# A change to a kernel

A Trainium2 kernel in raw Bass. Each change is traced through the code before it is run; then its result is given, and at the end why.

## The inputs

From the reference program:

~~~python
D_MODEL = 1024
BATCH = 1
SEQ = 512
DEPTH = 1
GRID_W = 64
N_MEM = 256
EPS = 1e-6
Q_BLOCK = 128
NA_HEADS = 8
NA_HEAD_DIM = 64
NA_WIN_R = 8
NA_WIN_C = 16
MLA_HEADS = 8
MLA_NOPE = 64
MLA_ROPE = 32
MLA_V = 64
MLA_Q_RANK = 384
MLA_KV_RANK = 256
ROPE_BASE = 10000.0
MEM_HEADS = 4
MEM_HEAD_DIM = 128
N_EXPERTS = 16
EC_FACTOR = 2
EXPERT_FF = 1024
NA_W = NA_HEADS * NA_HEAD_DIM
MLA_W = MLA_HEADS * MLA_V
MEM_W = MEM_HEADS * MEM_HEAD_DIM
N_BRANCH = 3
IN_SIZES = [NA_W, NA_W, NA_W, MLA_Q_RANK, MLA_KV_RANK, MLA_ROPE, MEM_W, N_BRANCH * D_MODEL]
IN_COLS = int(sum(IN_SIZES))
IN_SPLITS = [int(v) for v in np.cumsum(IN_SIZES)[:-1]]
kernel_name = 'hybrid_na_mla_mem_ec_block'
_drawn_inputs = setup_inputs
def setup_inputs(seed: int = 0) -> dict:
    key = jax.random.key(seed)
    ks = jax.random.split(key, 24)
    L = DEPTH
    nrm = lambda k, shape: jax.random.normal(k, shape, jnp.float32)
    w = lambda k, shape, fan_in: nrm(k, shape) * (fan_in ** -0.5)
    gain = lambda k, shape: 1.0 + 0.05 * nrm(k, shape)
    return {
        'x': nrm(ks[0], (BATCH, SEQ, D_MODEL)),
        'mem': nrm(ks[1], (BATCH, N_MEM, D_MODEL)),
        'g_mix': gain(ks[2], (L, D_MODEL)),
        'w_in': w(ks[3], (L, D_MODEL, IN_COLS), D_MODEL),
        'na_rpb': 0.1 * nrm(ks[4], (L, NA_HEADS, 2 * NA_WIN_R - 1, 2 * NA_WIN_C - 1)),
        'mla_q_norm': gain(ks[5], (L, MLA_Q_RANK)),
        'w_mla_uq': w(ks[6], (L, MLA_Q_RANK, MLA_HEADS * (MLA_NOPE + MLA_ROPE)), MLA_Q_RANK),
        'mla_kv_norm': gain(ks[7], (L, MLA_KV_RANK)),
        'w_mla_ukv': w(ks[8], (L, MLA_KV_RANK, MLA_HEADS * (MLA_NOPE + MLA_V)), MLA_KV_RANK),
        'g_mem': gain(ks[9], (L, D_MODEL)),
        'w_mem_kv': w(ks[10], (L, D_MODEL, 2 * MEM_W), D_MODEL),
        'w_o_na': w(ks[11], (L, NA_W, D_MODEL), NA_W),
        'w_o_mla': w(ks[12], (L, MLA_W, D_MODEL), MLA_W),
        'w_o_mem': w(ks[13], (L, MEM_W, D_MODEL), MEM_W),
        'w_out': w(ks[14], (L, D_MODEL, D_MODEL), D_MODEL),
        'g_ffn': gain(ks[15], (L, D_MODEL)),
        'w_router': w(ks[16], (L, D_MODEL, N_EXPERTS), D_MODEL),
        'b_router': 0.01 * nrm(ks[17], (L, N_EXPERTS)),
        'w_gate': w(ks[18], (L, N_EXPERTS, D_MODEL, EXPERT_FF), D_MODEL),
        'w_up': w(ks[19], (L, N_EXPERTS, D_MODEL, EXPERT_FF), D_MODEL),
        'w_down': w(ks[20], (L, N_EXPERTS, EXPERT_FF, D_MODEL), EXPERT_FF),
        'g_final': gain(ks[21], (D_MODEL,)),
    }
def setup_inputs(seed=0):
    import zlib
    import numpy as np
    out = dict(_drawn_inputs(seed))
    spreads = {}
    factors = {'g_mix': 3.988,
     'na_rpb': 4.811,
     'mla_q_norm': 8.0,
     'mla_kv_norm': 8.0,
     'g_mem': 7.014,
     'b_router': 64.0,
     'g_ffn': 8.0}
    for name, (base, spread) in spreads.items():
        noise = np.random.default_rng([zlib.crc32(name.encode()), seed]).standard_normal(out[name].shape)
        drawn = base * np.exp(spread * noise) if base else spread * noise
        out[name] = __import__('jax').numpy.asarray(drawn.astype(out[name].dtype))
    for name, factor in factors.items():
        out[name] = (out[name] * factor).astype(out[name].dtype)
    return out
~~~

## The kernel

This version passes the check below. Parts that the changes do not touch are left out, as marked.

~~~python
from contextlib import ExitStack
import numpy as np
import concourse.bass as bass
from concourse import mybir
F32 = mybir.dt.float32
F32R = mybir.dt.float32r
U32 = mybir.dt.uint32
ACT = mybir.ActivationFunctionType
ALU = mybir.AluOpType
AX = mybir.AxisListType
P = 128
D = 1024
S = 512
GRID_W = 64
ROWS = S // GRID_W
N_MEM = 256
EPS = 1e-6
NA_HEADS, NA_DIM = 8, 64
WIN_R, WIN_C = 8, 16
MLA_HEADS, NOPE, ROPE, MLA_V = 8, 64, 32, 64
Q_RANK, KV_RANK = 384, 256
ROPE_BASE = 10000.0
MEM_HEADS, MEM_DIM = 4, 128
N_EXP, FF = 16, 1024
CAP = 2 * S // N_EXP
NA_W = NA_HEADS * NA_DIM
MEM_W = MEM_HEADS * MEM_DIM
MLA_QK = NOPE + ROPE
KB = D // P
TB = S // P
MB = N_MEM // P
PAIRS = N_EXP // 2
HALF = D // 2
C_Q, C_K, C_V = 0, NA_W, 2 * NA_W
C_CQ = 3 * NA_W
C_CKV = C_CQ + Q_RANK
C_KR = C_CKV + KV_RANK
C_QM = C_KR + ROPE
C_GATE = C_QM + MEM_W
MASKED = -1.0e30
QUARTERS = 4
NORM_PARTS = 8
LOWEST = -3.0e38
G_MIX, G_MEM, G_Q, G_KV, G_FFN = 0, KB, 2 * KB, 2 * KB + 3, 2 * KB + 5
GAIN_ROWS = 3 * KB + 5
COLS_PER_TILE = P // ROWS
RPB_R, RPB_C = 2 * WIN_R - 1, 2 * WIN_C - 1
TOEP_U = 3 * COLS_PER_TILE
RPB_PITCH, RPB_PAD = 64, 16
RPB_BUF = ROWS * NA_HEADS * ROWS * RPB_PITCH
SLOT_FIRST, SLOT_PREV, SLOT_MID, SLOT_NEXT, SLOT_LAST = range(5)
SLOTS = [(SLOT_FIRST, 0, True, False), (SLOT_PREV, -1, True, False), (SLOT_MID, 0, True, True),
         (SLOT_NEXT, 1, False, True), (SLOT_LAST, 0, False, True)]
def key_tiles(qb):
    return list(range(max(qb - 1, 0), min(qb + 1, TB - 1) + 1))
def table_slots(qb):
    if qb == 0:
        return SLOT_FIRST, SLOT_NEXT - SLOT_FIRST, 2
    if qb == TB - 1:
        return SLOT_PREV, SLOT_LAST - SLOT_PREV, 2
    return SLOT_PREV, 1, 3
def plan():
    jobs, steps = [], []
    def job(src, c0, n, kb):
        jobs.append((src, c0, n, kb))
        return len(jobs) - 1
    def tile(kind, args, j=None):
        steps.append(("tile", kind, args, j, 0))
    def pieces(kind, args, j, n_k, n):
        cuts = list(range(0, n_k, n))
        return ([[("part", kind, args, j, k, k + n)] for k in cuts[:-1]]
                + [[("tile", kind, args, j, cuts[-1])]])
    def weave(phase, numbers, fillers):
        n = 0
        for i, u in enumerate(numbers):
            steps.append(("unit", u, phase))
            end = len(fillers) * (i + 1) // len(numbers)
            for f in fillers[n:end]:
                steps.extend(f)
            n = end
    steps += [("rms", "mem"), ("split", 0, 0, QUARTERS)]
    for kb in range(KB):
        tile("memT", (kb,))
    steps += [("split", 1, 0, QUARTERS), ("rms", "x")]
    for c in range(2):
        j = job("mem_kv", 256 * c, 256, KB)
        for i in range(2):
            tile("kmem", (2 * c + i, i), j)
        steps.append(("end", j))
    for c in range(2):
        j = job("mem_kv", MEM_W + 256 * c, 256, KB)
        for m in range(MB):
            tile("vmem", (m, c), j)
            for kb in range(2):
                tile("nT", (2 * (MB * c + m) + kb,))
        steps.append(("end", j))
    for kind, c0 in (("qna", C_Q), ("kna", C_K)):
        for c in range(2):
            j = job("in", c0 + 256 * c, 256, KB)
            for i in range(2):
                tile(kind, (2 * c + i, i), j)
            steps.append(("end", j))
    for c in range(2):
        j = job("in", C_V + 256 * c, 256, KB)
        for t in range(TB):
            tile("vna", (t, c), j)
        steps.append(("end", j))
    na, mem, mla = (FIRST_UNIT[b] for b in ("na", "mem", "mla"))
    woven = []
    for kind, c0, i0, n in (("cq", C_CQ, 0, 1), ("cq", C_CQ + P, 1, 2), ("ckv", C_CKV, 0, 2)):
        j = job("in", c0, P * n, KB)
        for i in range(n):
            if (kind, i) == ("ckv", 1):
                woven.append([("tile", "ssq", ("q",), None, 0)])
                norm_q = len(woven) + 1
            woven += pieces(kind, (i0 + i, i), j, KB, 2)
        woven[-1].append(("end", j))
    j = job("in", C_KR - NOPE, MLA_QK, KB)
    woven += pieces("kpe", (), j, KB, 2)
    woven[-1].append(("end", j))
    woven.append([("tile", "ssq", ("kv",), None, 0)])
    norm_kv = len(woven) + 1
    j = job("in", C_QM, 256, KB)
    for i in range(2):
        woven += pieces("qmem", (i, i), j, KB, 2)
    woven[-1].append(("end", j))
    for n in range(NORM_PARTS + 3):
        woven[norm_q + n // 2].append(("norm", "q", n))
    for n in range(NORM_PARTS + 2):
        woven[norm_kv + n // 2].append(("norm", "kv", n))
    weave(0, range(na, mem), woven)
    j = job("in", C_QM + 256, 256, KB)
    woven = []
    for i in range(2):
        woven += pieces("qmem", (2 + i, i), j, KB, 2)
    woven[-1].append(("end", j))
    weave(0, range(mem, mem + TB), woven)
    weave(0, range(mem + TB, mla), [[("rope_load",)], [], [("rotate_key",)], []])
    j = job("uq", 0, 4 * MLA_QK, Q_RANK // P)
    j_kv = job("ukv", 0, 1024, KV_RANK // P)
    weave(0, range(mla, mla + DRAIN), [[("latent", 0, 3)]] + [[("tile", "uq", (i, i), j, 0)] for i in range(3)] + [[]])
    steps.append(("latent", 3, 5))
    tile("uq", (3, 3), j)
    steps.append(("end", j))
    j = job("uq", 4 * MLA_QK, 4 * MLA_QK, Q_RANK // P)
    for i in range(3):
        tile("uk", (i,), j_kv)
    for i in range(4):
        tile("uq", (4 + i, i), j)
        tile("uk", (3 + i,), j_kv)
    tile("uk", (7,), j_kv)
    woven = [[("tile", "vmla", (t,), j_kv, 0)] for t in range(TB)]
    woven[-1] += [("end", j_kv), ("end", j)]
    weave(1, range(mla, mla + COPY_LAG), woven)
    weave(1, range(mla + COPY_LAG, len(UNITS) + DRAIN), [])
    for n, (br, wo) in enumerate(((0, "o_na"), (2, "o_mem"), (1, "o_mla"))):
        for half in range(2):
            j = job(wo, 512 * half, 512, 4)
            for i in range(4):
                tile("o", (br, i), j)
            steps.append(("end", j))
            for c in range(2):
                j = job("in", C_GATE + br * D + 512 * half + 256 * c, 256, KB)
                for i in range(2):
                    tile("gate", (n, 4 * half + 2 * c + i, i), j)
                steps.append(("end", j))
    for c in range(4):
        j = job("out", 256 * c, 256, KB)
        for t in range(TB):
            tile("out", (t, c), j)
        steps.append(("end", j))
        for kb in range(2 * c - 4, 2 * c - 2):
            if kb >= 0:
                steps.append(("route", kb))
        for kb in range(2 * c - 2, 2 * c):
            if kb >= 0:
                steps.append(("turn_h", kb))
    for kb in (4, 5):
        steps.append(("route", kb))
    for kb in (6, 7):
        steps.append(("turn_h", kb))
    for kb in (6, 7):
        steps.append(("route", kb))
    ordered, queued = [], []
    for n, st in enumerate(steps):
        if st[0] == "end":
            ordered += queued
            queued = []
            if st[1] + 2 < len(jobs):
                if any(later[0] == "unit" for later in steps[n + 1:n + 3]):
                    queued = [("split", st[1] + 2, q, q + 1) for q in range(QUARTERS)]
                else:
                    ordered.append(("split", st[1] + 2, 0, QUARTERS))
            continue
        if queued and (st[0] == "latent" or st[0] in ("tile", "part") and st[3] == queued[0][1]):
            ordered += queued
            queued = []
        ordered.append(st)
        if queued and st[0] == "unit":
            ordered.append(queued.pop(0))
    steps = ordered
    return jobs, steps
def units_of(branch):
    if branch == "mem":
        return [(branch, g, qb, None) for g in range(2) for qb in range(TB)]
    return [(branch, g, qb, hp) for g in range(4) for qb in range(TB) for hp in range(2)]
UNITS, FIRST_UNIT, GROUPS = [], {}, []
for _br in ("na", "mem", "mla"):
    FIRST_UNIT[_br] = len(UNITS)
    UNITS += units_of(_br)
    _n = 4 if _br == "mem" else 8
    GROUPS += [(_br, g, u, u + _n) for g, u in enumerate(range(FIRST_UNIT[_br], len(UNITS), _n))]
NORM_LAG, TURN_LAG, COPY_LAG, VALUE_LAG, OUT_LAG = 1, 2, 3, 4, 5
DRAIN = OUT_LAG
PHASES = [(0, FIRST_UNIT["mla"]), (FIRST_UNIT["mla"], len(UNITS))]
def unit_at(step, lag=0):
    _, i, phase = step
    first, end = PHASES[phase]
    return i - lag if first <= i - lag < end else None
def group_ending(step, lag):
    u = unit_at(step, lag)
    return next((n for n, g in enumerate(GROUPS) if u is not None and g[3] - 1 == u), None)
def copier(u):
    return int(u % 4 == 3)
def copies_until(u, which):
    return sum(copier(v) == which for v in range(u))
def group_of(u):
    return next(n for n, g in enumerate(GROUPS) if g[2] <= u < g[3])
def width_of(branch, qb):
    return P * len(key_tiles(qb)) if branch == "na" else S
def build(nc, ins, out):
    jobs, steps = plan()
    n_jobs = len(jobs)
    acc_of, part_acc, y_acc, bank_of = {}, {}, {}, {}
    n_acc = 0
    banks = [0, 1, 2]
    open_tile, open_y = None, None
    for n, st in enumerate(steps):
        if st[0] in ("tile", "part"):
            if st[4] == 0:
                open_tile = (banks.pop(0), [])
            open_tile[1].append(n)
            if st[0] == "tile":
                acc_of[n] = n_acc
                part_acc.update((m, n_acc) for m in open_tile[1])
                bank_of[n_acc] = open_tile[0]
                banks.append(open_tile[0])
                n_acc += 1
        elif st[0] == "unit" and unit_at(st, VALUE_LAG) is not None:
            u = unit_at(st, VALUE_LAG)
            br, _, qb, hp = UNITS[u]
            if br == "mem":
                if qb == TB - 1:
                    y_acc[group_of(u)] = n_acc
# ... lines 255 to 267 left out
    def uses_until(b, n):
        return sum(bank_of[a] == b for a in range(n))
    acc_at = {}
    for n, st in enumerate(steps):
        if st[0] == "tile":
            acc_at[(st[1],) + st[2]] = acc_of[n]
    job_end = {st[3]: acc_of[n] + 1 for n, st in enumerate(steps) if st[0] == "tile" and st[3] is not None}
    last_gate = max(a for k, a in acc_at.items() if k[0] == "gate")
    n_phase = [y_acc[5] + 2, y_acc[9] + 1]
    with ExitStack() as ctx:
        base = -(-nc.sbuf_base // 64) * 64
        def at(name, shape, off, dt=F32):
            return nc.alloc_sbuf_tensor_at(name, shape, dt, offset=base + off)
        K = 1024
# ... lines 282 to 308 left out
        ckv_lo = at("ckv_lo", [P, 2, S], 184 * K, F32R)
        q_mla = at("q_mla", [MLA_QK, MLA_HEADS, S], 120 * K)
        k_mla = at("k_mla", [MLA_QK, MLA_HEADS, S], 140 * K)
        v_mla = at("v_mla", [P, TB, MLA_HEADS * MLA_V], 112 * K)
        rope_cs = at("rope_cs", [MLA_QK, 2, S], 136 * K)
        probs = [at(f"probs{i}", [P, S], (200 + 2 * i) * K) for i in range(3)]
        square = [at(f"square{i}", [P, S], (148 + 2 * i) * K) for i in range(3)]
        rope_a = at("rope_a", [MLA_QK, S], 112 * K)
        rope_b = at("rope_b", [MLA_QK, S], 114 * K)
        y_hi, y_lo = {}, {}
        for g in range(4):
# ... lines 320 to 337 left out
        R = 176 * K
# ... lines 339 to 361 left out
        SM = 206 * K
# ... lines 363 to 373 left out
        bank = [ctx.enter_context(nc.psum_tensor(f"bank{i}", [P, 512], F32)) for i in range(8)]
        ACC, SC, TR = bank[0:3], bank[3:6], bank[6:8]
        rpb_rows = nc.dram_tensor("rpb_rows", (ROWS, NA_HEADS * ROWS, RPB_PITCH), F32, kind="Internal").ap()
        hn_rows = nc.dram_tensor("hn_rows", (S, D), F32, kind="Internal").ap()
        def sem(name):
            return ctx.enter_context(nc.semaphore(name))
        gains_in, rpb_zeroed, rpb_in, toep_in = (sem(x) for x in ("gains_in", "rpb_zeroed", "rpb_in", "toep_in"))
        mem_in = [sem(f"mem_in{m}") for m in range(MB)]
        x_in = [sem(f"x_in{t}") for t in range(TB)]
        rope_in, bias_in, resid_in, route_in = (sem(x) for x in ("rope_in", "bias_in", "resid_in", "route_in"))
        raw_in = [sem(f"raw_in{i}") for i in range(2)]
        w_hi_ready, w_lo_ready = sem("w_hi_ready"), sem("w_lo_ready")
# ... lines 386 to 391 left out
        sq_ready, latent_hi = sem("sq_ready"), sem("latent_hi")
        latent_ready, rope_ready, kpe_spread = sem("latent_ready"), sem("rope_ready"), sem("kpe_spread")
        score_done, max_done, exp_done, p_ready, t_done = (sem(x) for x in ("score_done", "max_done", "exp_done", "p_ready", "t_done"))
        pt_done = [sem("pt_done_act"), sem("pt_done_dve")]
        silu_ready, gate_used, merged_hi, merged_lo = sem("silu_ready"), sem("gate_used"), sem("merged_hi"), sem("merged_lo")
        dve_seq = sem("dve_seq")
# ... lines 398 to 408 left out
        fin_g_in, fin_sq, fin_root, fin_inv, fin_ready, out_done = (sem(x) for x in ("fin_g_in", "fin_sq", "fin_root", "fin_inv", "fin_ready", "out_done"))
        w_src = {"in": ins["w_in"][0], "mem_kv": ins["w_mem_kv"][0], "uq": ins["w_mla_uq"][0],
                 "ukv": ins["w_mla_ukv"][0], "o_na": ins["w_o_na"][0], "o_mla": ins["w_o_mla"][0],
                 "o_mem": ins["w_o_mem"][0], "out": ins["w_out"][0]}
# ... lines 413 to 415 left out
        def job_shape(j):
            return jobs[j][3], jobs[j][2]
        def w_view(t, j):
            kb, n = job_shape(j)
            return t[:, 0:kb * n].rearrange("p (k n) -> p k n", k=kb)
        def wait_read(eng, n):
            for b in range(3):
                if uses_until(b, n) > 0:
                    eng.wait_ge(acc_free[b], uses_until(b, n))
        def wait_tile_read(eng, a):
            eng.wait_ge(acc_free[bank_of[a]], use_of[a] + 1)
        def wait_acc_bank(eng, a):
            if use_of[a] > 0:
                eng.wait_ge(acc_free[bank_of[a]], use_of[a])
        def quarters(j, q, end):
            n = jobs[j][2] * jobs[j][3] // QUARTERS
            return slice(n * q, n * end)
        def y_part(parts, br, g, hp):
            return parts[{"na": 0, "mla": 1, "mem": 2}[br], 2 * g + hp if br == "mem" else g]
        def probs_out(eng, u, which):
            br, _, qb, hp = UNITS[u]
            g = group_of(u)
            eng.wait_ge(t_done, u + 1)
            first = next(v for v in range(GROUPS[g][2], GROUPS[g][3]) if copier(v) == which)
            if u == first and GROUPS[g][:2] == ("mla", 0):
                eng.wait_ge(acc_done, acc_at["vmla", TB - 1] + 1)
            elif u == first and g >= 2:
                eng.wait_ge(acc_done, y_acc[g - 2] + (2 if GROUPS[g - 2][0] == "mem" else 1))
            buf = probs_t[g % 2]
            cols = slice(P * qb, P * qb + P)
            if br == "mem":
                dst = buf[:, :, 0:2, cols]
                src = TR[u % 2][:].rearrange("p (a b n) -> p a b n", a=2, b=2)
# ... lines 449 to 456 left out
        def tok_banks(t):
            return (bank[2], bank[3]) if t % 2 == 0 else (bank[6], bank[7])
        block = ctx.enter_context(nc.Block())
        @block.sync
        def _(sp):
            def load_job(j):
                src, c0, n, kb = jobs[j]
                if j >= 2:
                    sp.wait_ge(w_lo_ready, QUARTERS * (j - 1))
                sp.dma_start(w_view(w_raw[j % 2], j),
                             w_src[src][:, c0:c0 + n].rearrange("(k p) n -> p k n", p=P)).then_inc(raw_in[j % 2], 16)
            for m in range(MB):
                sp.dma_start(mem_tok[:, m, :], ins["mem"][0, P * m:P * m + P, :]).then_inc(mem_in[m], 16)
            load_job(0)
            for row, name, n in ((G_MIX, "g_mix", KB), (G_MEM, "g_mem", KB), (G_Q, "mla_q_norm", 3),
# ... lines 472 to 499 left out
            def load_gate_up(e, i, c):
                src = ins[("w_gate", "w_up")[c // 2]][0, e, (c % 2) * 512:(c % 2 + 1) * 512, :]
                sp.dma_start(gu_w[i][c][:], src.rearrange("(k p) n -> p k n", p=P)).then_inc(gu_in[i][c], 16)
            def load_down(e, c):
                src = ins["w_down"][0, e, c * 512:(c + 1) * 512, :]
                sp.dma_start(down_w[c][:], src.rearrange("(k p) n -> p k n", p=P)).then_inc(down_in[c], 16)
# ... lines 506 to 519 left out
            def next_gate_up(j, i, m):
                sp.wait_ge(chunk_used, 6 * j + (3 * i - 5 + m))
                load_gate_up(2 * j + i, i, 2 * m)
                sp.wait_ge((gate_mm, up_mm)[m], 2 * j + (i - 1))
                load_gate_up(2 * j + i, i, 2 * m + 1)
            def next_down(j, i):
                sp.wait_ge(chunk_used, 6 * j + 3 * i)
                load_down(2 * j + i, 0)
                sp.wait_ge(down_mm, 2 * j + i)
                load_down(2 * j + i, 1)
# ... lines 530 to 550 left out
        def _(pool):
# ... lines 552 to 578 left out
            pool.wait_ge(rope_ready, 1)
            pool.wait_ge(exp_done, FIRST_UNIT["mla"])
            pool.wait_ge(acc_done, n_phase[0])
            for h in range(MLA_HEADS):
                pool.tensor_copy(k_mla[NOPE:MLA_QK, h, :], k_pe[NOPE:MLA_QK, :]).then_inc(kpe_spread, 1)
            pool.wait_ge(gate_used, 3 * KB)
            pool.iota(tok_int[:], pattern=[[1, S]], base=0, channel_multiplier=0).then_inc(pool_seq, 1)
# ... lines 586 to 595 left out
        def _(act):
            def split_hi(j, q, end):
                if q == 0:
                    act.wait_ge(raw_in[j % 2], 16 * (j // 2 + 1))
                    if j >= 2:
                        act.wait_ge(acc_done, job_end[j - 2])
                part = quarters(j, q, end)
                act.activation(w_hi[j % 2][:, part], w_raw[j % 2][:, part], ACT.Copy).then_inc(w_hi_ready, end - q)
            def root_table(n):
                act.activation(stat[:, 61 + n:62 + n], eps_col[:], ACT.Sqrt)
            def rms(which):
                tok, loaded, s0, cnt = (mem_tok, mem_in, 0, MB) if which == "mem" else (x_tok, x_in, MB, TB)
                for t in range(cnt):
                    act.wait_ge(loaded[t], 16)
                    if s0 + t > 0:
                        act.wait_ge(sumsq_done, s0 + t)
                    act.activation(junk[:], tok[:, t, :], ACT.Square, accum_out=stat[:, s0 + t:s0 + t + 1]).then_inc(sumsq_done, 1)
                act.wait_ge(sumsq_done, s0 + cnt)
                act.activation(stat[:, 8 + s0:8 + s0 + cnt], stat[:, s0:s0 + cnt], ACT.Sqrt, scale=1.0 / D, bias=eps_col[:]).then_inc(root_done, 1)
            act.wait_ge(const_ready, 2)
            root_table(0)
            act.wait_ge(zeros_ready, 1)
            act.dma_start(rpb_rows.rearrange("a b n -> (a b n)").rearrange("(p n) -> p n", p=P), rpb_zeros[:]).then_inc(rpb_zeroed, 16)
            n_hi = n_copy = n_out = n_gate = 0
            n_units = 0
            for n, st in enumerate(steps):
                if st[0] == "split":
                    split_hi(*st[1:])
                    continue
                if st[0] == "rms":
                    rms(st[1])
                    continue
                if st[0] == "rope_load":
                    act.wait_ge(max_done, FIRST_UNIT["mem"])
                    act.dma_start(rope_cs[NOPE:MLA_QK, 0, :], ins["rope_cos"]).then_inc(rope_in, 16)
                    act.dma_start(rope_cs[NOPE:MLA_QK, 1, :], ins["rope_sin"]).then_inc(rope_in, 16)
                    continue
                if st[0] == "latent":
                    act.wait_ge(latent_ready, 5)
                    act.wait_ge(acc_done, y_acc[4] + 2 if st[1] == 0 else n_phase[0])
                    for i in range(st[1], st[2]):
                        dst, src = (cq_hi[:, i, :], c_q[:, i, :]) if i < 3 else (ckv_hi[:, i - 3, :], c_kv[:, i - 3, :])
                        act.activation(dst, src, ACT.Copy).then_inc(latent_hi, 1)
                    continue
                if st[0] in ("route", "part", "rotate_key", "norm"):
                    continue
                if st[0] == "turn_h":
                    kb = st[1]
                    act.wait_ge(hnt_ps, kb + 1)
                    if kb >= 2:
                        act.wait_ge(routed, kb - 1)
                    act.activation(hn_t[kb % 2][:], TR[kb % 2][:], ACT.Copy, scale=gain_t[:, G_FFN + kb:G_FFN + kb + 1]).then_inc(hnt_ready, 1)
                    continue
                if st[0] == "unit":
                    u = unit_at(st, COPY_LAG)
                    if u is not None and copier(u) == 0:
                        probs_out(act, u, 0)
                    u = unit_at(st)
                    if u is not None:
                        br, _, qb, _ = UNITS[u]
                        act.wait_ge(max_done, u + 1)
                        if u >= 3:
                            act.wait_ge(t_done, u - 2)
                        w = width_of(br, qb)
                        src = probs[u % 3] if br == "na" else SC[u % 3]
                        if br == "mem":
                            for hp in range(2):
                                part = slice(256 * hp, 256 * hp + 256)
# ... lines 664 to 670 left out
                    if g is not None:
                        br = GROUPS[g][0]
                        for hp in range(2 if br == "mem" else 1):
                            a = y_acc[g] + hp
                            act.wait_ge(acc_done, a + 1)
# ... lines 676 to 692 left out
                if (kind, args) == ("vmla", (0,)):
                    wait_read(act, acc_at["uq", MLA_HEADS - 1, 3] + 1)
                act.wait_ge(acc_done, a + 1)
                if kind in ("memT", "nT"):
# ... lines 697 to 712 left out
                elif kind == "vna":
                    t, c = args
                    act.wait_ge(table_ready, 1)
                    act.activation(v_na[:, t, 256 * c:256 * c + 256], ps[:, 0:256], ACT.Copy).then_inc(acc_free[bank_of[a]], 1)
                elif kind == "qmem":
                    act.activation(q_mem[:, args[0], :], ps[:], ACT.Copy, scale=MEM_DIM ** -0.5).then_inc(acc_free[bank_of[a]], 1)
                elif kind in ("cq", "ckv"):
                    i = args[0]
                    if kind == "ckv":
                        act.wait_ge(acc_done, acc_at["ssq", "q"] + 1)
                    act.activation(square[i][:], ps[:], ACT.Square).then_inc(sq_ready, 1)
                    dst = c_q if kind == "cq" else c_kv
                    act.activation(dst[:, i, :], ps[:], ACT.Copy).then_inc(acc_free[bank_of[a]], 1)
                elif kind == "ssq":
                    width = Q_RANK if args[0] == "q" else KV_RANK
                    if args[0] == "kv":
                        act.wait_ge(latent_ready, 3)
                    act.activation(rms_root[:], ps[:], ACT.Sqrt, scale=1.0 / width, bias=eps_col[:]).then_inc(acc_free[bank_of[a]], 1)
                elif kind == "kpe":
                    act.activation(k_pe[NOPE:MLA_QK, :], ps[NOPE:MLA_QK, :], ACT.Copy, scale=MLA_QK ** -0.5).then_inc(acc_free[bank_of[a]], 1)
                elif kind == "uq":
                    act.activation(q_mla[0:NOPE, args[0], :], ps[0:NOPE, :], ACT.Copy).then_inc(hi_done, 1)
                    n_hi += 1
                elif kind == "uk":
                    act.activation(k_mla[0:NOPE, args[0], :], ps[0:NOPE, :], ACT.Copy, scale=MLA_QK ** -0.5).then_inc(acc_free[bank_of[a]], 1)
                elif kind == "vmla":
                    act.activation(v_mla[:, args[0], :], ps[:], ACT.Copy).then_inc(acc_free[bank_of[a]], 1)
# ... lines 740 to 779 left out
        def _(pe):
# ... lines 781 to 783 left out
            def passes(n_k, ps, lhs, rhs, k0=0, end=None):
                for k in range(k0, n_k if end is None else end):
                    (l_hi, l_lo), (r_hi, r_lo) = lhs(k), rhs(k)
                    pe.matmul(ps, l_hi, r_hi, start=(k == 0), stop=False)
                    pe.matmul(ps, l_hi, r_lo, start=False, stop=False)
                    last = pe.matmul(ps, l_lo, r_hi, start=False, stop=(k == n_k - 1))
                if end is None:
                    last.then_inc(acc_done, 1)
            def scores(u):
# ... lines 793 to 796 left out
                if br == "na":
                    kts = key_tiles(qb)
                    part = slice(NA_DIM * hp, NA_DIM * hp + NA_DIM)
                    pe.matmul(SC[u % 3][:, 0:P * len(kts)], q_na[part, g, rows], k_na[part, g, P * kts[0]:P * (kts[-1] + 1)],
                              start=True, stop=True).then_inc(score_done, 1)
                elif br == "mem":
                    for h in range(2):
                        last = pe.matmul(SC[u % 3][:, 256 * h:256 * h + 256], q_mem[:, 2 * g + h, rows], k_mem[:, 2 * g + h, :],
# ... lines 805 to 809 left out
            def turn(u):
                pe.wait_ge(p_ready, u + 1)
                if u >= 2:
                    pe.wait_ge(pt_done[copier(u - 2)], copies_until(u - 1, copier(u - 2)))
                for j in range(width_of(UNITS[u][0], UNITS[u][2]) // P):
                    last = pe.transpose(TR[u % 2][:, P * j:P * j + P], probs[u % 3][:, P * j:P * j + P], ident[:])
                last.then_inc(t_done, 1)
            def values(u):
                br, g, qb, hp = UNITS[u]
                n = group_of(u)
                if br == "mem" and qb < TB - 1 or hp == 0:
                    return
                for which in range(2):
                    pe.wait_ge(pt_done[which], copies_until(u + 1, which))
                buf = probs_t[n % 2]
                a = y_acc[n]
                if br == "mem":
                    for hp in range(2):
                        wait_acc_bank(pe, a + hp)
# ... lines 829 to 839 left out
                for j, kt in enumerate(kts):
                    for hp in range(2):
                        c0 = P * g + 64 * hp
                        last = pe.matmul(ps[64 * hp:64 * hp + 64, cols], v[:, kt, c0:c0 + 64], buf[:, hp, j, cols],
                                         start=(j == 0), stop=(j == len(kts) - 1))
                if qb == TB - 1:
                    last.then_inc(acc_done, 1)
            for n, st in enumerate(steps):
                if st[0] in ("split", "rms", "latent", "rotate_key", "norm", "rope_load"):
                    continue
                if st[0] == "turn_h":
# ... lines 851 to 858 left out
                if st[0] == "route":
# ... lines 860 to 863 left out
                    continue
                if st[0] == "unit":
                    u = unit_at(st)
                    if u is not None:
                        if u == FIRST_UNIT["na"]:
                            wait_read(pe, acc_at["vna", TB - 1, 1] + 1)
                            pe.wait_ge(table_ready, 1)
                        if u == FIRST_UNIT["mem"]:
                            wait_tile_read(pe, acc_at["qmem", 1, 1])
                        if u == FIRST_UNIT["mem"] + TB:
                            wait_tile_read(pe, acc_at["qmem", 3, 1])
                        if u == FIRST_UNIT["mla"]:
                            pe.wait_ge(kpe_spread, MLA_HEADS)
                        if u >= FIRST_UNIT["mla"] and u == GROUPS[group_of(u)][2]:
                            h = 2 * UNITS[u][1] + 1
                            wait_read(pe, max(acc_at["uq", h, h % 4], acc_at["uk", h]) + 1)
                        scores(u)
                    u = unit_at(st, TURN_LAG)
# ... lines 882 to 893 left out
                if j is not None:
                    pe.wait_ge(w_lo_ready, QUARTERS * (j + 1))
                    wh, wl = w_view(w_hi[j % 2], j), w_view(w_lo[j % 2], j)
                def w_cols(c0, c):
                    return lambda k: (wh[:, k, c0:c0 + c], wl[:, k, c0:c0 + c])
                if kind in ("memT", "nT"):
                    kb, = args
# ... lines 901 to 905 left out
                    continue
                if kind == "ssq":
                    cnt = 3 if args[0] == "q" else 2
                    pe.wait_ge(sq_ready, 3 if args[0] == "q" else 5)
                    for i in range(cnt):
                        last = pe.matmul(ps[:], ones[:], square[i][:], start=(i == 0), stop=(i == cnt - 1))
                    last.then_inc(acc_done, 1)
                    continue
                nt = lambda k: (nt_hi[:, k, :], nt_lo[:, k, :])
                if (kind, args) == ("kmem", (0, 0)):
                    wait_read(pe, acc_at["memT", KB - 1] + 1)
                if (kind, args) == ("qna", (0, 0)):
                    wait_read(pe, acc_at["nT", KB - 1] + 1)
                if kind == "kmem":
                    passes(KB, ps[:, 0:N_MEM], w_cols(P * args[1], P), lambda k: (memt_hi[:, k, :], memt_lo[:, k, :]))
                elif kind == "vmem":
                    m = args[0]
                    passes(KB, ps[:, 0:256], lambda k: (memt_hi[:, k, P * m:P * m + P], memt_lo[:, k, P * m:P * m + P]), w_cols(0, 256))
                elif kind in ("qna", "kna", "cq", "ckv", "qmem"):
                    passes(KB, ps[:], w_cols(P * args[1], P), nt, k0, end)
                elif kind == "gate":
                    passes(KB, ps[:], w_cols(P * args[2], P), nt)
                elif kind == "kpe":
                    passes(KB, ps[0:MLA_QK, :], w_cols(0, MLA_QK), nt, k0, end)
                elif kind == "vna":
                    t = args[0]
                    passes(KB, ps[:, 0:256], lambda k: (nt_hi[:, k, P * t:P * t + P], nt_lo[:, k, P * t:P * t + P]), w_cols(0, 256))
                elif kind == "uq":
                    pe.wait_ge(latent_ready, 8)
                    passes(3, ps[0:MLA_QK, :], w_cols(MLA_QK * args[1], MLA_QK), lambda k: (cq_hi[:, k, :], cq_lo[:, k, :]))
                elif kind == "uk":
                    pe.wait_ge(latent_ready, 10)
                    passes(2, ps[0:NOPE, :], w_cols((NOPE + MLA_V) * args[0], NOPE), lambda k: (ckv_hi[:, k, :], ckv_lo[:, k, :]))
                elif kind == "vmla":
                    t = args[0]
                    vh = wh.rearrange("p k (h c) -> p k h c", h=MLA_HEADS)[:, :, :, NOPE:NOPE + MLA_V]
                    vl = wl.rearrange("p k (h c) -> p k h c", h=MLA_HEADS)[:, :, :, NOPE:NOPE + MLA_V]
                    passes(2, ps[:], lambda k: (ckv_hi[:, k, P * t:P * t + P], ckv_lo[:, k, P * t:P * t + P]),
                           lambda k: (vh[:, k], vl[:, k]))
                elif kind == "o":
                    br, i = args
                    passes(4, ps[:], w_cols(P * i, P), lambda k: (y_hi[br, k][:], y_lo[br, k][:]))
                elif kind == "out":
                    t = args[0]
                    if args == (0, 0):
                        for k in range(KB):
                            pe.wait_ge(merged_lo, k + 1)
                            passes(KB, ps[:, 0:256], lambda k: (m_hi[:, k, 0:P], m_lo[:, k, 0:P]), w_cols(0, 256), k,
                                   k + 1 if k < KB - 1 else None)
                        continue
                    passes(KB, ps[:, 0:256], lambda k: (m_hi[:, k, P * t:P * t + P], m_lo[:, k, P * t:P * t + P]), w_cols(0, 256))
            wait_read(pe, n_acc)
            pe.wait_ge(logit_ready, 1)
            for t in range(TB):
                last = pe.transpose(bank[1][:, N_EXP * t:N_EXP * t + N_EXP], logit_t[:, P * t:P * t + P], ident[0:N_EXP, 0:N_EXP])
# ... lines 961 to 968 left out
            def turn_rows():
                for kb in range(KB):
                    last = pe.transpose(bank[6 + kb // 4][:, P * (kb % 4):P * (kb % 4) + P], xs_cur[:, P * kb:P * kb + P], ident[:])
                last.then_inc(xs_tr, 1)
            def send(e, tiles):
                for t in tiles:
                    if t == 0:
                        pe.wait_ge(y_ready, e + 1)
                    if t >= 2:
                        pe.wait_ge(summed, 2 * TB * e + 2 * (t - 1))
                    for hf in range(2):
                        rows = slice(CAP * hf, CAP * hf + CAP)
                        for part, y in enumerate((ye_hi, ye_lo)):
                            last = pe.matmul(tok_banks(t)[hf][:], one_hot[rows, P * t:P * t + P], y[rows, :],
                                             start=(part == 0), stop=(part == 1))
                    last.then_inc(comb_ps, 1)
# ... lines 985 to 1031 left out
        def _(dve):
            chain = [0]
            def link(ins_):
                chain[0] += 1
                ins_.then_inc(dve_seq, 1)
                dve.wait_ge(dve_seq, chain[0])
            def split_lo(j, q, end):
                dve.wait_ge(w_hi_ready, QUARTERS * j + end)
                part = quarters(j, q, end)
                dve.tensor_tensor(w_lo[j % 2][:, part], w_raw[j % 2][:, part],
                                  w_hi[j % 2][:, part].bitcast(F32), ALU.subtract).then_inc(w_lo_ready, end - q)
            def inverse(r):
                link(dve.reciprocal(r, r))
# ... lines 1045 to 1047 left out
            def scale_rows(which):
                tok, s0, cnt = (mem_tok, 0, MB) if which == "mem" else (x_tok, MB, TB)
                dve.wait_ge(root_done, 1 if which == "mem" else 2)
                inverse(stat[:, 8 + s0:8 + s0 + cnt])
                for t in range(cnt):
                    dve.tensor_scalar(tok[:, t, :], tok[:, t, :], stat[:, 8 + s0 + t:9 + s0 + t], None, ALU.mult).then_inc(xn_ready, 1)
            n_hi = n_gate = 0
            def minus_hi(dst, ps, hi):
                return dve.tensor_tensor(dst, ps, hi.bitcast(F32), ALU.subtract)
            def norm(which, n):
                a = acc_at["ssq", which]
                dve.wait_ge(acc_free[bank_of[a]], use_of[a] + 1)
                if n < NORM_PARTS:
                    w = S // NORM_PARTS
                    cols = slice(w * n, w * n + w)
                    link(dve.reciprocal(rms_root[:, cols], rms_root[:, cols]))
                    return
                c, g0 = (c_q, G_Q) if which == "q" else (c_kv, G_KV)
                i = n - NORM_PARTS
                dve.scalar_tensor_tensor(c[:, i, :], c[:, i, :], gain_t[:, g0 + i:g0 + i + 1], rms_root[:],
                                         ALU.mult, ALU.mult).then_inc(latent_ready, 1)
            def rotate(dst, src, cos, sin):
                swap = [16 * (q // 16) + (q % 16 + 8) % 16 for q in range(32)]
                rows = slice(NOPE, MLA_QK)
                link(dve.stream_shuffle(rope_b[rows, :], src, swap))
                link(dve.tensor_tensor(rope_b[rows, :], rope_b[rows, :], sin, ALU.mult))
                link(dve.tensor_tensor(rope_a[rows, :], src, cos, ALU.mult))
                return dve.tensor_tensor(dst, rope_a[rows, :], rope_b[rows, :], ALU.add)
            for n, st in enumerate(steps):
                if st[0] in ("route", "turn_h", "part", "rope_load"):
                    continue
                if st[0] == "split":
                    split_lo(*st[1:])
                    continue
                if st[0] == "rms":
                    scale_rows(st[1])
                    continue
                if st[0] == "latent":
                    for i in range(st[1], st[2]):
                        dve.wait_ge(latent_hi, i + 1)
                        dst, hi, src = ((cq_lo, cq_hi, c_q), (ckv_lo, ckv_hi, c_kv))[i // 3]
                        k = i % 3
                        dve.tensor_tensor(dst[:, k, :], src[:, k, :], hi[:, k, :].bitcast(F32), ALU.subtract).then_inc(latent_ready, 1)
                    continue
                if st[0] == "norm":
                    norm(*st[1:])
                    continue
                if st[0] == "rotate_key":
                    dve.wait_ge(rope_in, 32)
                    dve.wait_ge(acc_free[bank_of[acc_at["kpe",]]], use_of[acc_at["kpe",]] + 1)
                    rotate(k_pe[NOPE:MLA_QK, :], k_pe[NOPE:MLA_QK, :], rope_cs[NOPE:MLA_QK, 0, :], rope_cs[NOPE:MLA_QK, 1, :]).then_inc(rope_ready, 1)
                    dve.wait_ge(rope_ready, 1)
                    continue
                if st[0] == "unit":
                    u = unit_at(st, COPY_LAG)
                    if u is not None and copier(u) == 1:
                        probs_out(dve, u, 1)
                    u = unit_at(st)
                    if u is not None:
                        br, g, qb, hp = UNITS[u]
                        dve.wait_ge(score_done, u + 1)
                        m = soft_m[:, u % 4, :]
                        if br == "na":
                            if u >= 3:
                                dve.wait_ge(t_done, u - 2)
                            s0, ds, ns = table_slots(qb)
                            w = P * ns
                            bias = table[:, 2 * g + hp, s0:s0 + ds * (ns - 1) + 1:ds, :]
                            link(dve.tensor_tensor(probs[u % 3][:, 0:w].rearrange("p (a b) -> p a b", a=ns),
                                                   SC[u % 3][:, 0:w].rearrange("p (a b) -> p a b", a=ns), bias, ALU.add))
                            dve.tensor_reduce(m[:, 0:1], probs[u % 3][:, 0:w], AX.X, ALU.max, negate=True).then_inc(max_done, 1)
                        elif br == "mem":
                            dve.tensor_reduce(m, SC[u % 3][:].rearrange("p (a b) -> p a b", a=2), AX.X, ALU.max, negate=True).then_inc(max_done, 1)
                        else:
                            dve.tensor_reduce(m[:, 0:1], SC[u % 3][:], AX.X, ALU.max, negate=True).then_inc(max_done, 1)
                    u = unit_at(st, NORM_LAG)
                    if u is not None:
                        br, _, qb, _ = UNITS[u]
                        dve.wait_ge(exp_done, u + 1)
                        nh = 2 if br == "mem" else 1
                        link(dve.reciprocal(soft_r[:, u % 4, 0:nh], soft_s[:, u % 4, 0:nh]))
                        for hp in range(nh):
                            part = slice(256 * hp, 256 * hp + 256) if nh == 2 else slice(0, width_of(br, qb))
                            last = dve.tensor_scalar(probs[u % 3][:, part], probs[u % 3][:, part], soft_r[:, u % 4, hp:hp + 1], None, ALU.mult)
                        last.then_inc(p_ready, 1)
                    g = group_ending(st, OUT_LAG)
                    if g is not None:
                        br = GROUPS[g][0]
                        for hp in range(2 if br == "mem" else 1):
                            a = y_acc[g] + hp
                            n_hi += 1
                            dve.wait_ge(hi_done, n_hi)
                            minus_hi(y_part(y_lo, br, GROUPS[g][1], hp)[:], ACC[bank_of[a]][:], y_part(y_hi, br, GROUPS[g][1], hp)[:]).then_inc(acc_free[bank_of[a]], 1)
                    continue
                kind, args = st[1], st[2]
                a = acc_of[n]
                ps = ACC[bank_of[a]]
                if kind in ("memT", "nT"):
                    kb, = args
                    n_hi += 1
                    dve.wait_ge(hi_done, n_hi)
                    if kind == "memT":
                        dst, src, hi, g0 = memt_lo[:, kb, :], ps[:, 0:N_MEM], memt_hi[:, kb, :], G_MEM
                    else:
                        dst, src, hi, g0 = nt_lo[:, kb, :], ps[:], nt_hi[:, kb, :], G_MIX
                    dve.scalar_tensor_tensor(dst, src, gain_t[:, g0 + kb:g0 + kb + 1], hi.bitcast(F32),
                                             ALU.mult, ALU.subtract).then_inc(acc_free[bank_of[a]], 1)
                elif kind == "uq":
                    n_hi += 1
                    dve.wait_ge(hi_done, n_hi)
                    rotate(q_mla[NOPE:MLA_QK, args[0], :], ps[NOPE:MLA_QK, :], rope_cs[NOPE:MLA_QK, 0, :],
                           rope_cs[NOPE:MLA_QK, 1, :]).then_inc(acc_free[bank_of[a]], 1)
                    dve.wait_ge(acc_free[bank_of[a]], use_of[a] + 1)
                elif kind == "gate":
                    br_n, d, _ = args
                    i = n_gate % 4
                    dve.wait_ge(acc_free[bank_of[a]], use_of[a] + 1)
                    if br_n == 0:
                        dve.tensor_tensor(merged[:, d, :], branch_o[i][:], gate_s[n_gate % 2][:], ALU.mult).then_inc(gate_used, 1)
                    else:
                        link(dve.tensor_tensor(branch_o[i][:], branch_o[i][:], gate_s[n_gate % 2][:], ALU.mult))
                        dve.tensor_tensor(merged[:, d, :], merged[:, d, :], branch_o[i][:], ALU.add).then_inc(gate_used, 1)
                    n_gate += 1
                    dve.wait_ge(gate_used, n_gate)
                    if br_n == 2:
                        dve.wait_ge(merged_hi, d + 1)
                        dve.tensor_tensor(m_lo[:, d, :], merged[:, d, :], m_hi[:, d, :].bitcast(F32), ALU.subtract).then_inc(merged_lo, 1)
                elif kind == "out":
                    t, c = args
                    dve.wait_ge(acc_done, a + 1)
                    dve.wait_ge(resid_in, 16 * TB)
                    cols = slice(256 * c, 256 * c + 256)
                    dve.tensor_tensor(h_tok[:, t, cols], ps[:, 0:256], h_tok[:, t, cols], ALU.add).then_inc(acc_free[bank_of[a]], 1)
            dve.wait_ge(hsq_done, 4 * TB)
            dve.tensor_reduce(stat[:, 16:16 + TB], h_part[:], AX.X, ALU.add).then_inc(hsum_ready, 1)
# ... lines 1183 to 1216 left out
            def gained_rows():
                for b in range(2):
                    g4 = gain_t[:, G_FFN + 4 * b:G_FFN + 4 * b + 4].unsqueeze(2).broadcast_to([P, 4, P])
                    last = dve.tensor_tensor(xs_t[:, 4 * b:4 * b + 4, :], bank[6 + b][:].rearrange("p (k n) -> p k n", k=4), g4, ALU.mult)
                last.then_inc(xs_t_ready, 1)
            def add_rows(e):
                for t in range(TB):
                    dve.wait_ge(comb_ps, TB * e + (t + 1))
                    for hf in range(2):
                        cols = slice(HALF * hf, HALF * hf + HALF)
                        dve.tensor_tensor(h_tok[:, t, cols], tok_banks(t)[hf][:], h_tok[:, t, cols], ALU.add).then_inc(summed, 1)
# ... lines 1228 to 1257 left out
INPUTS = ["x", "mem", "g_mix", "w_in", "na_rpb", "mla_q_norm", "w_mla_uq", "mla_kv_norm", "w_mla_ukv", "g_mem",
# ... lines 1259 to 1273 left out
def kernel(**inputs):
# ... lines 1275 to 1280 left out
    for name, a in given.items():
        arrays[f"in_{name}"] = a
        aps[name] = nc.dram_tensor(f"in_{name}", a.shape, mybir.dt.from_np(a.dtype), kind="ExternalInput").ap()
    out = nc.dram_tensor("out", (1, S, D), F32, kind="ExternalOutput").ap()
# ... lines 1285 to 1287 left out
~~~

## The check

Each version is built for the chip and then run in the instruction-level simulator with its race detector on. The run must end, and the outputs must be finite and agree with the reference within bounds. A version can fail by a data race, a semaphore race, a deadlock, NaN or inf, wrong values, a read of memory that it has not written, or a refusal by the build. The simulator fills memory that was never written with NaN and refuses most reads of bytes that still belong to an earlier tile. The race detector takes semaphore waits and drains, with what follows from them, as order. Queue order serves between TensorE's matmuls and transposes, except in the row-tile case below; on another engine it does not order a compute instruction's write after an earlier compute instruction's read, whatever the distance. It also counts as data races, when nothing orders them, two engines on one PSUM bank and 32-partition quadrant, reads included; two matmuls from different row tiles of one tiling mode into one bank and quadrant; and two Pool instructions in which different Q7 cores both read or both write the same 16 partitions, the cores being counted from each operand's start partition. A wait on an engine's compute instruction covers its earlier compute instructions. Most reads of SBUF or PSUM bytes last written under another tensor's name are refused, padding included.

## Change 1, to the kernel above

~~~diff
--- before.py
+++ after.py
@@ -107,39 +107,38 @@
         steps.append(("end", j))
     na, mem, mla = (FIRST_UNIT[b] for b in ("na", "mem", "mla"))
     woven = []
-    for kind, c0, i0, n in (("cq", C_CQ, 0, 1), ("cq", C_CQ + P, 1, 2), ("ckv", C_CKV, 0, 2)):
+    for kind, c0, i0, n in (("cq", C_CQ, 0, 1), ("cq", C_CQ + P, 1, 2), ("qmem", C_QM, 0, 2), ("qmem", C_QM + 256, 2, 2)):
         j = job("in", c0, P * n, KB)
         for i in range(n):
-            if (kind, i) == ("ckv", 1):
+            if (kind, i0 + i) == ("qmem", 1):
                 woven.append([("tile", "ssq", ("q",), None, 0)])
                 norm_q = len(woven) + 1
             woven += pieces(kind, (i0 + i, i), j, KB, 2)
         woven[-1].append(("end", j))
-    j = job("in", C_KR - NOPE, MLA_QK, KB)
-    woven += pieces("kpe", (), j, KB, 2)
-    woven[-1].append(("end", j))
-    woven.append([("tile", "ssq", ("kv",), None, 0)])
-    norm_kv = len(woven) + 1
-    j = job("in", C_QM, 256, KB)
-    for i in range(2):
-        woven += pieces("qmem", (i, i), j, KB, 2)
-    woven[-1].append(("end", j))
     for n in range(NORM_PARTS + 3):
-        woven[norm_q + n // 2].append(("norm", "q", n))
-    for n in range(NORM_PARTS + 2):
-        woven[norm_kv + n // 2].append(("norm", "kv", n))
+        woven[norm_q + n].append(("norm", "q", n))
     weave(0, range(na, mem), woven)
-    j = job("in", C_QM + 256, 256, KB)
+    j = job("in", C_CKV, 256, KB)
     woven = []
     for i in range(2):
-        woven += pieces("qmem", (2 + i, i), j, KB, 2)
+        woven += pieces("ckv", (i, i), j, KB, 2)
     woven[-1].append(("end", j))
-    weave(0, range(mem, mem + TB), woven)
-    weave(0, range(mem + TB, mla), [[("rope_load",)], [], [("rotate_key",)], []])
+    woven[2].append(("rope_load",))
+    weave(0, range(mem, mla), woven)
+    j_k = job("in", C_KR - NOPE, MLA_QK, KB)
     j = job("uq", 0, 4 * MLA_QK, Q_RANK // P)
     j_kv = job("ukv", 0, 1024, KV_RANK // P)
-    weave(0, range(mla, mla + DRAIN), [[("latent", 0, 3)]] + [[("tile", "uq", (i, i), j, 0)] for i in range(3)] + [[]])
+    norms = [("norm", "kv", n) for n in range(NORM_PARTS + 2)]
+    weave(0, range(mla, mla + DRAIN), [
+        [("tile", "ssq", ("kv",), None, 0), ("latent", 0, 3)],
+        norms[:3],
+        [("tile", "uq", (0, 0), j, 0)] + norms[3:5],
+        [("tile", "uq", (1, 1), j, 0)] + norms[5:8],
+        [("tile", "uq", (2, 2), j, 0)] + norms[8:]])
     steps.append(("latent", 3, 5))
+    tile("kpe", (), j_k)
+    steps.append(("end", j_k))
+    steps.append(("rotate_key",))
     tile("uq", (3, 3), j)
     steps.append(("end", j))
     j = job("uq", 4 * MLA_QK, 4 * MLA_QK, Q_RANK // P)
@@ -187,7 +186,7 @@
             ordered += queued
             queued = []
             if st[1] + 2 < len(jobs):
-                if any(later[0] == "unit" for later in steps[n + 1:n + 3]):
+                if any(later[0] == "unit" for later in steps[n + 1:n + 6]):
                     queued = [("split", st[1] + 2, q, q + 1) for q in range(QUARTERS)]
                 else:
                     ordered.append(("split", st[1] + 2, 0, QUARTERS))
@@ -631,7 +630,7 @@
                     act.dma_start(rope_cs[NOPE:MLA_QK, 1, :], ins["rope_sin"]).then_inc(rope_in, 16)
                     continue
                 if st[0] == "latent":
-                    act.wait_ge(latent_ready, 5)
+                    act.wait_ge(latent_ready, 3 if st[1] == 0 else 8)
                     act.wait_ge(acc_done, y_acc[4] + 2 if st[1] == 0 else n_phase[0])
                     for i in range(st[1], st[2]):
                         dst, src = (cq_hi[:, i, :], c_q[:, i, :]) if i < 3 else (ckv_hi[:, i - 3, :], c_kv[:, i - 3, :])
@@ -931,7 +930,7 @@
                     t = args[0]
                     passes(KB, ps[:, 0:256], lambda k: (nt_hi[:, k, P * t:P * t + P], nt_lo[:, k, P * t:P * t + P]), w_cols(0, 256))
                 elif kind == "uq":
-                    pe.wait_ge(latent_ready, 8)
+                    pe.wait_ge(latent_ready, 6)
                     passes(3, ps[0:MLA_QK, :], w_cols(MLA_QK * args[1], MLA_QK), lambda k: (cq_hi[:, k, :], cq_lo[:, k, :]))
                 elif kind == "uk":
                     pe.wait_ge(latent_ready, 10)
~~~

### Trace

1. The hunks, in diff order.
- `plan()`, NA weave: the `ckv`, `kpe` and kv `ssq` tiles leave it. Both `qmem` jobs are now in it. The q `ssq` goes before `qmem` 1. The q norms are spread one per woven item.
- `plan()`, mem weave: `ckv` pieces run across eight units, and `("rope_load",)` is appended to `woven[2]`. The old four-item weave with `rope_load` and `rotate_key` is gone.
- `plan()`, MLA drain weave: kv `ssq`, `latent 0..3`, kv norms and `uq` 0..2. After it come `latent 3..5`, `kpe`, `end j_k`, `rotate_key` and `uq` 3. This touches `rope_cs`, `rope_a`, `rope_b`, `k_pe`, `rms_root`, `square` and ACC banks 0..2.
- Look-ahead for queued splits: 3 steps become 6 in the slice bound (`n + 6`).
- ACT `latent`: the wait on `latent_ready` is now 3 or 8 instead of 5.
- PE `uq`: the wait on `latent_ready` is now 6 instead of 8.

2. NA weave indices. `cq` gives 4 + 8 = 12 items and `qmem` 0 gives 4, so the `ssq` item has index 16 and `norm_q` is 18. `qmem` 1, 2 and 3 bring the list to 17 + 12 = 29 items. Norms n = 0..10 go to indices 18..28, and 28 is the last item. No index overflows. The condition `(kind, i0 + i) == ("qmem", 1)` is true once only, since the second job has i0 = 2.

3. Is a job split too late or out of order? Name the jobs a = cq, b = cq, c = qmem, d = qmem, e = ckv, f = `j_k`, g = uq0, h = ukv, i = uq1. Ends come in the order a, b, c, d, e, f, g, so the splits are c, d, e, f, g, h, i. `split g` is queued at the end of e. One quarter goes after unit mla, and the rest are flushed before `latent` by `st[0] == "latent"`. `uq` (0, 0) comes later, so g is ready. Jobs f and g use opposite parities and are both resident when `kpe` runs. `split h` waits for `job_end[f]`, the `kpe` tile, which PE issues without needing h. This closes.

4. Does the wider look-ahead change another split? After the first `vna` end, the slice `steps[n + 1:n + 6]` holds four tiles and an `end`. The first unit is at n + 6, outside it. After `end j_k` it holds rotate_key, uq, end, uk, uk. After the uq0 end it holds uk, uk, uk, uq, uk. No unit appears in any of these, so these splits stay immediate.

5. `latent_ready` counts, all incremented by DVE. The q norms give 3 and `latent 0..3` gives 6. The kv norms give 8 and `latent 3..5` gives 10. ACT waits 3 before `cq_hi` and 8 before `ckv_hi`, PE `uq` waits 6 and `uk` waits 10. Each count matches its producer. ACT's kv `ssq` still waits 3 before it overwrites `rms_root`, which covers the q norms' reads.

6. `square`. `ckv` writes squares 0 and 1 after `acc_done` reaches the q `ssq`. The kv `ssq` waits `sq_ready` 5. Do the `kpe_spread` copies into `k_mla` (140K to 156K, over the squares at 148K) overtake the kv `ssq`? Pool waits `rope_ready` 1. That follows DVE's wait on the `kpe` release, which follows ACT's wait on `acc_done` of `kpe`, a later TensorE instruction than the kv `ssq`. This closes.

7. ACC banks. At step mem + 7 the open `ckv` 1 tile holds one bank and the mem values need two, which makes three in all. Call the open one x and the others y and z. The kv `ssq` takes y and `uq` 0 takes z. At step mla + 3 the second mem group's values take x and y. Then `uq` 1 takes z and `uq` 2 takes x. Group 5 is released at step mla + 4, before `uq` 2 needs x. The exact allocation for values is partly left out, but three banks suffice and no cycle shows in the printed lines.

8. `rope_cs` load. ACT issues two DMAs, each `.then_inc(rope_in, 16)`, after `act.wait_ge(max_done, FIRST_UNIT["mem"])`. They now follow unit mem + 2. Whose bytes lay at 136K is left out. The earlier position no longer follows ACT's `acc_done` wait for the last NA group (OUT_LAG at mem + 4), so this stays open without a guess.

9. Who waits for the load before the first read of `rope_cs`? The only printed wait is in DVE's `rotate_key` branch: `dve.wait_ge(rope_in, 32)`. Previously `rotate_key` sat in the mem weave after unit mem + 6, ahead of every `uq`. Now DVE meets, in order:
- unit mla + 2, then `uq` (0, 0)
- unit mla + 3, then `uq` (1, 1)
- unit mla + 4, then `uq` (2, 2)
- `latent 3..5`, `kpe`, and then `rotate_key` with the wait.

The `uq` branch runs `dve.wait_ge(hi_done, n_hi)` and then `rotate(...)`, passing `rope_cs[NOPE:MLA_QK, 0, :]` and `[..., 1, :]`. Inside `rotate`, the second and third instructions read `sin` and `cos`. The branch has no `rope_in` wait.

10. Does another chain order the DMA before that read? `hi_done` comes from ACT's `q_mla` activation. ACT started the DMAs many steps earlier and never waits for `rope_in` in its printed branches. The issue of a DMA is not its completion: the Trainium skill's DMA page says the full increment of 16 is what shows the data landed. PE's `latent_ready` and `w_lo_ready` waits lead back to other DMAs (`raw_in`), and the same page says that the same queue or engine is not a substitute for the completion wait. DVE's step loop is printed whole, and its three missing lines 1045 to 1047 come before any `rope_load`. Elapsed time of several units probably puts the bytes in place, yet a detector that takes only waits and drains as order sees a DMA write and a DVE read of `rope_cs` with nothing between. The suspicion stands.

11. Remaining places. `rope_a` and `rope_b` are shared by the three `uq` rotations and the key rotation. The three inner instructions are linked through `dve_seq`. The `uq` branch then waits `acc_free` for its own final add, so reuse is ordered. `kpe` as a single tile has k0 = 0 and increments `acc_done` once. `uk` follows `latent 3..5` and `split h`. Units of phase 1 still wait `kpe_spread`, which follows `rope_ready`, and nothing PE does before that needs the spread.

12. Weighing. Job order, banks and `latent_ready` counts hold, and no deadlock appears. The moved `rotate_key` took the sole `rope_in` wait behind three `uq` rotations. The first unordered access is the `sin` multiply of `uq` (0, 0), and it is unordered on every schedule. The bytes are written under their own name and likely landed by then, so the report expected is a data race rather than an unwritten read or wrong values. The open question of step 8 would also be a data race.

Verdict before the run: it fails with a data race (chance of passing: 4 in 100).

### Result

The version failed with a data race.

~~~text
RaceCondition: Single-core race (core 0)
READ(rope_cs_84) without proper synchronization with prior op WRITE(rope_cs_84) that updates rope_in to 32, but this READ only waited on rope_in >= 0. The prior op is SDMA packets on HWDGE queue of Activation (qActDynamicHW) engines 0,1,2,3,4,5,6,7,8,9,10,11,12,13,14,15 (#2 on engine 0).
Prior Instruction I-907 : ACT DMACopy out=[dt.float32@rope_cs_84_set+66048:[[1024, 32], [1, 512]]] in=[dt.float32@in_rope_sin_set:[[512, 32], [1, 512]]] queue=qActDynamicHW mode=Copy oob_is_err=True cce_op=AluOpType.bypass single_packet=False ant_dge_precooked=True  update:S[rope_in]+=16
Current Instruction I-6174 : DVE TensorTensor wait:S[dve_seq]>=86 out=[dt.float32@rope_b_92_set+32768:[[512, 32], [1, 512]]] in=[dt.float32@rope_b_92_set+32768:[[512, 32], [1, 512]], dt.float32@rope_cs_84_set+66048:[[1024, 32], [1, 512]]] op=AluOpType.mult  update:S[dve_seq]++1
~~~

## Trying a fix

Step 9 found this fault. `I-907`, the ACT DMA of `in_rope_sin`, raises `rope_in` to 32; `I-6174`, the `sin` multiply in `rotate`, waits only on `dve_seq` 86, so `rope_in >= 0`. The `uq` branch must itself wait for 32, which keeps the moved `rotate_key`.

~~~diff
--- before.py
+++ after.py
@@ -1155,4 +1155,5 @@
                     n_hi += 1
                     dve.wait_ge(hi_done, n_hi)
+                    dve.wait_ge(rope_in, 32)
                     rotate(q_mla[NOPE:MLA_QK, args[0], :], ps[NOPE:MLA_QK, :], rope_cs[NOPE:MLA_QK, 0, :],
                            rope_cs[NOPE:MLA_QK, 1, :]).then_inc(acc_free[bank_of[a]], 1)
~~~

The count 32 is the sum of both table loads, so each `uq` rotation then follows both. ACT issues them in the mem weave behind NA maxima only, which DVE has already passed, so no cycle arises. `rotate_key` keeps its own wait. The remaining risk is hidden behind the first fault: `rms_root` now stays live past `latent 0..3` and the first `uq` tiles, and its address is left out. That weighs moderately against a pass. Chance of passing: 82 in 100.

The patched version passed the check.

The pass confirms that the wait closes the race and that no further fault shows in the check; the patched version was not run on a chip. The patch cures the fault and gives up nothing of the change. Its repeats in later `uq` tiles, and the wait kept in `rotate_key`, add no order. The forecast's "behind NA maxima only" is false: in ACT's stream the loads also follow its `max_done` wait for unit mem + 2. Its `rms_root` risk, a guess at a left-out address, did not show.

## Why change 1 failed

The message names the missing wait, and the Trainium skill's DMA page gives the rule: only the full completion increment shows that the data landed. Both loads share one semaphore, so the wait must ask for both increments.

Before the change, `rotate_key` ran ahead of all `uq` tiles. DVE is one in-order stream, so that one wait covered every later read of `rope_cs`.

A chip is exposed to stale cos/sin. The loads are issued several units earlier, so a wrong value is unlikely in practice, but nothing guarantees it (not run).

The trace in hindsight. The trace's forecast was right, by the real cause. Step 9 decided it, step 10 ruled out another chain, and step 12 named the very `sin` multiply of the message.

Step 11 is too narrow where it says `rope_a` and `rope_b` are "shared by the three `uq` rotations and the key rotation": all eight `uq` tiles call `rotate`. The ordering it describes holds for each of them.

Step 8 rested on left-out lines about the bytes at 136K. The patched version keeps the early `rope_load`, and the check finds no race there. Step 7 rested partly on the left-out bank allocation, and the pass settles it for the check.

To carry over. When a step that holds the only wait on a DMA's semaphore is moved later in an engine's stream, list every reader of the loaded buffer, on that engine and on any engine that relied on the wait through it, and check that each still follows that wait or another one for the full count.
